# A change to a kernel

A Trainium2 kernel in Tile. Each change is traced through the code before it is run; then its result is given, and at the end why.

## The inputs

From the reference program:

~~~python
D_MODEL = 1024
BATCH = 1
SEQ = 256
DEPTH = 2
ROPE_THETA = 10000.0
LN_EPS = 1e-5
ATT_GROUPS = ((128, 1), (512, 4), (2048, 16))
ATT_HEADS_PER_GROUP = 4
ATT_HEADS = ATT_HEADS_PER_GROUP * len(ATT_GROUPS)
ATT_HEAD_DIM = 128
ATT_BLOCK = 128
ATT_OUT = ATT_HEADS_PER_GROUP * ATT_HEAD_DIM
LRU_WIDTH = D_MODEL
LRU_BLOCKS = 16
LRU_BLOCK_DIM = LRU_WIDTH // LRU_BLOCKS
CONV_WIDTH = 4
LRU_C = 8.0
RET_HEADS = 4
RET_DK = 256
RET_DV = 256
RET_CHUNK = 128
PEER_HEADS = 8
PEER_NKEYS = 128
PEER_EXPERTS = PEER_NKEYS * PEER_NKEYS
PEER_QDIM = 256
PEER_TOPK = 16
PEER_BLOCK = 128
DEEPNORM_ALPHA = (2 * DEPTH) ** 0.25
DEEPNORM_BETA = (8 * DEPTH) ** -0.25
IN_SPLITS = (ATT_HEADS * ATT_HEAD_DIM,) * 3 + (LRU_WIDTH,) * 2 + (RET_HEADS * RET_DK, RET_HEADS * RET_DK, RET_HEADS * RET_DV, RET_HEADS * RET_DV) + (D_MODEL,) * 3
D_IN = sum(IN_SPLITS)
BR_SPLITS = (ATT_OUT, LRU_WIDTH, RET_HEADS * RET_DV)
D_BR = sum(BR_SPLITS)
~~~

The reference program's inputs, by name, type and shape:

~~~text
x: float32 [1, 256, 1024]
w_in: float32 [2, 1024, 13824]
conv_w: float32 [2, 4, 1024]
conv_b: float32 [2, 1024]
lru_wa: float32 [2, 16, 64, 64]
lru_ba: float32 [2, 1024]
lru_wx: float32 [2, 16, 64, 64]
lru_bx: float32 [2, 1024]
lru_lambda: float32 [2, 1024]
w_branch: float32 [2, 2560, 1024]
w_out: float32 [2, 1024, 1024]
ln1_g: float32 [2, 1024]
ln1_b: float32 [2, 1024]
peer_wq: float32 [2, 1024, 2048]
peer_k1: float32 [2, 8, 128, 128]
peer_k2: float32 [2, 8, 128, 128]
peer_u: float32 [2, 16384, 1024]
peer_v: float32 [2, 16384, 1024]
ln2_g: float32 [2, 1024]
ln2_b: float32 [2, 1024]
~~~

## The kernel

This version passes the check below. Parts that the changes do not touch are left out, as marked.

~~~python
import math
from contextlib import ExitStack
import numpy as np
import concourse.bass as bass
import concourse.tile as tile
from concourse import mybir
from concourse._compat import with_exitstack
from concourse.masks import make_identity
F32 = mybir.dt.float32
F32R = mybir.dt.float32r
F16 = mybir.dt.float16
U32 = mybir.dt.uint32
AF = mybir.ActivationFunctionType
ALU = mybir.AluOpType
AX = mybir.AxisListType
S = 256
D = 1024
P = 128
KT = D // P
LAYERS = 2
NK = 128
H = 8
TOPK = 16
ALPHA = (2 * LAYERS) ** 0.25
EPS = 1e-5
NEG = -1e30
GSCALE = 2.0 ** 15
DILS = (1, 4, 16)
WINS = (128, 512, 2048)
OFF = {}
_o = 0
for _n, _w in (("aq", 1536), ("ak", 1536), ("av", 1536), ("lx", 1024), ("lg", 1024), ("rq", 1024),
               ("rk", 1024), ("rv", 1024), ("rg", 1024), ("ga", 1024), ("gb", 1024), ("gc", 1024)):
    OFF[_n] = _o
    _o += _w
def att_cols(name, g, p, part):
    base = OFF[name]
    cols = []
    for i in range(2):
        head = 4 * g + 2 * p + i
        cols += [base + head * 128 + part * 64 + c for c in range(64)]
    return cols
def plan():
    jobs = []
    for ct in range(8):
# ... lines 46 to 54 left out
    for hp in range(2):
# ... lines 56 to 63 left out
    for ct in range(8):
# ... lines 65 to 78 left out
    for ct in range(16):
# ... lines 80 to 88 left out
    def cols(w, c):
        return w[:, c].reshape(-1, P, len(c)).transpose(1, 0, 2)
    rng = np.arange
    for i, job in enumerate(jobs):
        dst = out[i]
# ... lines 94 to 123 left out
def tables():
    def rope(dim):
        inv = 10000.0 ** (-np.arange(0, dim, 2, dtype=np.float32) / np.float32(dim))
        ang = (np.arange(S, dtype=np.float32)[:, None] * inv.astype(np.float32)[None, :]).astype(np.float32)
        return np.cos(ang).astype(np.float32).T, np.sin(ang).astype(np.float32).T
# ... lines 129 to 137 left out
    mask = np.concatenate([np.concatenate([x[:P, :P], x[P:, :]], 1) for x in m], 1)
    dec = np.zeros((P, 4, 384), np.float32)
# ... lines 140 to 146 left out
    iota = np.broadcast_to(np.arange(P, dtype=np.float16)[None], (P, P))
# ... lines 148 to 150 left out
def build(ctx: ExitStack, tc: tile.TileContext, I, out, layers=LAYERS, dbg=None):
    nc = tc.nc
    mm = nc.tensor.matmul
    ctx.enter_context(tc.manual_schedule())
    cp = ctx.enter_context(tc.tile_pool(name="cp", bufs=1))
    st = ctx.enter_context(tc.tile_pool(name="st", bufs=2))
    ps = ctx.enter_context(tc.tile_pool(name="ps", bufs=2, space=bass.MemoryType.PSUM))
    ident = cp.tile([P, P], F32, name="ident")
    iota = cp.tile([P, P], F16, name="iota")
    par = cp.tile([P, LAYERS, 8, 8], F32, name="par")
    csp = cp.tile([P, LAYERS, 8], F32, name="csp")
    mhalf = cp.tile([P, 2], F32, name="mhalf")
    xh = cp.tile([P, KT, S], F32R, name="xh")
    xl = cp.tile([P, KT, S], F32R, name="xl")
    uid = [0]
    def nm(s):
        uid[0] += 1
        return f"{s}_{uid[0]}"
    def mmps():
        return ps.tile([P, 512], F32, tag="mm", name=nm("mm"), bufs=2)
    def sideps():
        return ps.tile([P, 512], F32, tag="side", name=nm("side"), bufs=2)
    def accps():
        return ps.tile([P, 512], F32, tag="acc", name=nm("acc"), bufs=4)
    def dump(name, ap):
        if dbg is not None and name in dbg:
            nc.sync.dma_start(dbg[name], ap)
    LA = 2
    RB = 4
    plan1 = plan()
    allj = [(l, j) for l in range(layers) for j in plan1]
    raws = {}
    parts = {}
    state = {"raw": 0, "split": 0}
    def on_pool(j):
        k = j[0]
        if k == "Q":
            return j[1] % 2 == 0
        if k == "U":
            return j[1] % 2 == 0 if j[1] < 64 else j[1] % 4 != 0
        if k == "V":
            return j[1] % 8 != 0 if j[1] < 64 else j[1] % 4 == 0
        return False
    def issue_raw():
        c = state["raw"]
        l, cc = divmod(c, len(plan1))
        raw = st.tile([P, 1024], F32, tag="raw", name=nm("raw"), bufs=RB)
        nc.sync.dma_start(raw, I["ws"][l, cc])
        raws[c] = raw
        state["raw"] += 1
    def ensure_split(i):
        while state["split"] <= min(i, len(allj) - 1):
            n = state["split"]
            while state["raw"] < min(n + RB, len(allj)):
                issue_raw()
            raw = raws.pop(n)
            h = st.tile([P, 1024], F32R, tag="wh", name=nm("wh"), bufs=LA + 1)
            lo = st.tile([P, 1024], F32R, tag="wl", name=nm("wl"), bufs=LA + 1)
            nc.scalar.copy(h, raw)
            eng = nc.gpsimd if on_pool(allj[n][1]) else nc.vector
            eng.tensor_tensor(lo, raw, h[:].bitcast(F32), op=ALU.subtract)
            parts[n] = (h, lo)
            state["split"] += 1
    side = {}
    multi = {"topk", "g"}
    credit = {}
    def add_side(cls, g):
        side.setdefault(cls, []).append(g)
        return g
    def step(cls):
        q = side[cls]
        while q:
            try:
                return next(q[0])
            except StopIteration:
                q.pop(0)
        return None
    def pump(b):
        for cls in list(side):
            if cls not in multi:
                step(cls)
                continue
            credit[cls] = min(credit.get(cls, 0.0) + b, b + 2.0)
            while credit[cls] > 0:
                c = step(cls)
                if c is None:
                    break
                credit[cls] -= c
    def drain(cls, g=None):
        q = side.get(cls, [])
        while q and (g is None or g in q):
            step(cls)
    def mm_t(o, h, lo, mh, ml, n=KT, base=0, koff=0):
        for k in range(n):
            w = h[:, base + k * P:base + (k + 1) * P]
            mm(o, lhsT=w, rhs=mh[:, koff + k, :], start=(k == 0), stop=False)
            mm(o, lhsT=w, rhs=ml[:, koff + k, :], start=False, stop=False)
        for k in range(n):
            mm(o, lhsT=lo[:, base + k * P:base + (k + 1) * P], rhs=mh[:, koff + k, :], start=False,
               stop=(k == n - 1))
    def mm_n(acc, h, lo, sh, sl, k2, last):
        for t in range(2):
            ts = slice(t * P, (t + 1) * P)
            for q in range(2):
                k = 2 * k2 + q
                first = k == 0
                mm(acc[t], lhsT=sh[:, k, ts], rhs=h[:, q * 512:(q + 1) * 512], start=first, stop=False)
                mm(acc[t], lhsT=sl[:, k, ts], rhs=h[:, q * 512:(q + 1) * 512], start=False, stop=False)
            for q in range(2):
                k = 2 * k2 + q
                mm(acc[t], lhsT=sh[:, k, ts], rhs=lo[:, q * 512:(q + 1) * 512], start=False,
                   stop=(last and q == 1))
    def split_from(h, lo, src):
        nc.scalar.copy(h, src)
        nc.vector.tensor_tensor(lo, src, h.bitcast(F32), op=ALU.subtract)
    def ln_part(t, n, acc, cx, X, sts):
        sl = X[:, t, n * 512:(n + 1) * 512]
        nc.vector.scalar_tensor_tensor(sl, sl, cx, acc, op0=ALU.mult, op1=ALU.add)
        nc.vector.bn_stats(sts[:, t, n, :], sl)
    def ln_tail(X, sts, eps, gb, pool, done):
        mv = pool.tile([P, 2, 2], F32, tag="lnmv", name=nm("lnmv"))
        v = pool.tile([P, 2, 2], F32, tag="lnv", name=nm("lnv"))
        for t in range(2):
            nc.vector.bn_aggr(mv[:, t, :], sts[:, t])
            nc.vector.tensor_scalar(v[:, t, 0:1], mv[:, t, 1:2], eps, None, op0=ALU.add)
            nc.gpsimd.tensor_tensor(v[:, t, 1:2], v[:, t, 0:1], mhalf[:, 0:1], op=ALU.pow)
        for t in range(2):
            x = X[:, t, :]
            nc.vector.scalar_tensor_tensor(x, x, mv[:, t, 0:1], gb[:, 0, :], op0=ALU.subtract, op1=ALU.mult)
            for n in range(2):
                y = X[:, t, n * 512:(n + 1) * 512]
                nc.vector.scalar_tensor_tensor(y, y, v[:, t, 1:2], gb[:, 1, n * 512:(n + 1) * 512],
                                               op0=ALU.mult, op1=ALU.add)
                nc.sync.dma_start(done[t * P:(t + 1) * P, n * 512:(n + 1) * 512], y)
                if done is out:
                    continue
                pt = sideps()
                for k in range(4):
                    nc.tensor.transpose(pt[:, k * P:(k + 1) * P], y[:, k * P:(k + 1) * P], ident)
                dst = slice(4 * n, 4 * n + 4)
                split_from(xh[:, dst, t * P:(t + 1) * P], xl[:, dst, t * P:(t + 1) * P],
                           pt.rearrange("p (k t) -> p k t", k=4))
    def load_gb(gb, names, l):
        for q, nme in enumerate(names):
            src = I[nme][l]
            nc.scalar.dma_start(gb[:, q, :], bass.AP(tensor=src.tensor, offset=src.offset, ap=[[0, P], [1, D]]))
    nc.vector.memset(mhalf, -0.5)
    with tc.tile_pool(name="init", bufs=1, reuse_waits="tile") as ip:
        x0 = [ip.tile([P, 2, S], F32, name=f"x0_{k}") for k in range(4)]
        for k in range(4):
            nc.scalar.dma_start(x0[k], I["xT"][:, 2 * k:2 * k + 2, :])
        while state["raw"] < RB:
            issue_raw()
        nc.scalar.dma_start(par, I["par"])
        nc.scalar.dma_start(iota, I["iota"])
        for k in range(4):
            split_from(xh[:, 2 * k:2 * k + 2, :], xl[:, 2 * k:2 * k + 2, :], x0[k])
            if k == 0:
                ensure_split(0)
    make_identity(nc, ident)
    def init_lru(ip):
        def T(n):
            return ip.tile([P, LAYERS, 8], F32, tag="i" + n, name=n)
        lam, ab, u, den, s1, s2, acc = [T(n) for n in ("lam", "ab", "u", "den", "s1", "s2", "accp")]
        nc.vector.tensor_scalar(lam, par[:, :, :, 7], -1.0, None, op0=ALU.mult)
        nc.vector.tensor_tensor(ab, lam, par[:, :, :, 7], op=ALU.min)
        nc.scalar.activation(u, ab, AF.Exp)
        nc.vector.tensor_scalar(par[:, :, :, 5:7], par[:, :, :, 5:7], 0.5, None, op0=ALU.mult)
        nc.vector.tensor_scalar(den, u, 2.0, None, op0=ALU.add)
        nc.vector.reciprocal(den, den)
        nc.vector.tensor_tensor(s1, u, den, op=ALU.mult)
        nc.vector.tensor_tensor(s2, s1, s1, op=ALU.mult)
        nc.vector.tensor_scalar(acc, s2, 1.0 / 17.0, 1.0 / 15.0, op0=ALU.mult, op1=ALU.add)
        yield 0
        for k in (13, 11, 9, 7, 5, 3, 1):
            nc.vector.tensor_tensor(acc, acc, s2, op=ALU.mult)
            nc.vector.tensor_scalar(acc, acc, 1.0 / k, None, op0=ALU.add)
        yield 0
        nc.vector.tensor_tensor(acc, acc, s1, op=ALU.mult)
        nc.vector.tensor_scalar(acc, acc, 2.0, None, op0=ALU.mult)
        nc.vector.tensor_scalar(lam, lam, 0.0, None, op0=ALU.max)
        nc.vector.tensor_tensor(acc, acc, lam, op=ALU.add)
        nc.vector.tensor_scalar(csp, acc, -2.0, None, op0=ALU.mult)
        yield 0
    J = {"i": 0}
    def run(jobs, body, budget):
        for job in jobs:
            i = J["i"]
            assert allj[i][1] == job, (allj[i], job)
            ensure_split(i + LA)
            h, lo = parts.pop(i)
            post = body(job, h, lo)
            pump(budget)
            if post is not None:
                post()
            J["i"] += 1
    def mixer(l, mp, xdram, xnext):
        rope = mp.tile([P, 4, S], F32, name=nm("rope"), tag="rope")
        mask = mp.tile([P, 1152], F32, name=nm("mask"), tag="cst")
        wg = mp.tile([P, 2, 8, P], F32, name=nm("wg"), tag="L8", bufs=7)
        nc.scalar.dma_start(wg, I["wgate"][l])
        nc.scalar.dma_start(rope, I["rope"])
        nc.scalar.dma_start(mask, I["mask"])
        if l == 0:
            add_side("lru", init_lru(mp))
        def L8(shape=(P, 8, S), dt=F32):
            return mp.tile(list(shape), dt, tag="L8", name=nm("L8"), bufs=7)
        def w2():
            return mp.tile([P, 512], F32, tag="w2", name=nm("w2"), bufs=6)
        def pr(ct, k):
            return par[:, l, ct, k:k + 1]
        tT = L8()
        gi = L8()
        V = {}
        def lru1(c, lx):
            xcs = []
            for q in range(2):
                ct = 2 * c + q
                src = lx[:, q * S:(q + 1) * S]
                xc = mp.tile([P, S], F32, tag="xc", name=nm("xc"), bufs=3)
                nc.vector.tensor_scalar(xc, src, pr(ct, 3), pr(ct, 4), op0=ALU.mult, op1=ALU.add)
                for k in (2, 1, 0):
                    sh = 3 - k
# ... lines 374 to 390 left out
        def lru2():
# ... lines 392 to 394 left out
            for q in range(4):
                c = slice(2 * q, 2 * q + 2)
                nc.vector.tensor_scalar(sq[:, c, :], tT[:, c, :], -1.0, 1e-33, op0=ALU.mult, op1=ALU.max)
                nc.vector.tensor_scalar(inv[:, c, :], tT[:, c, :], -1.0, 1.0, op0=ALU.mult, op1=ALU.add)
            yield 2.4
            nc.scalar.activation(sq, sq, AF.Sqrt)
            for c in range(8):
                nc.vector.reciprocal(inv[:, c, :], inv[:, c, :])
                nc.gpsimd.tensor_tensor(gi[:, c, :], gi[:, c, :], sq[:, c, :], op=ALU.mult)
                nc.gpsimd.tensor_tensor(gi[:, c, :], gi[:, c, :], inv[:, c, :], op=ALU.mult)
                yield 1.7
            for c in range(8):
                nc.vector.scalar_tensor_tensor(tT[:, c, :], tT[:, c, :], 1.0, inv[:, c, :], op0=ALU.add, op1=ALU.mult)
                nc.vector.tensor_tensor_scan(sq[:, c, :], tT[:, c, :], gi[:, c, :], 0.0, ALU.mult, ALU.add)
                yield 0.8
            dump(f"h{l}", sq)
        def body_lx(job, h, lo):
            ct = job[2]
            q = ct % 2
            if q == 0:
                V["p"] = mmps()
            pt = V["p"]
            mm_t(pt[:, q * S:(q + 1) * S], h, lo, xh, xl)
            def post():
                lx = w2()
                nc.scalar.copy(lx, pt)
                add_side("lru", lru1(ct // 2, lx))
                if ct == 7:
                    V["lru2"] = add_side("lru", lru2())
            return post if q else None
        jobs = [j for j in plan1]
        pos = [0]
        def take(n):
            r = jobs[pos[0]:pos[0] + n]
            pos[0] += n
            return r
        run(take(8), body_lx, 1.4)
        avs = {}
        def body_av(job, h, lo):
            g, k2 = job[2], job[3]
            if k2 == 0:
                V["acc"] = [accps(), accps()]
            acc = V["acc"]
            mm_n(acc, h, lo, xh, xl, k2, k2 == 3)
            def post():
                a = mp.tile([P, 2, 512], F32, tag="r4", name=nm("av"), bufs=5)
                for t in range(2):
                    nc.scalar.copy(a[:, t, :], acc[t])
                avs[g] = a
            return post if k2 == 3 else None
        run(take(12), body_av, 1.4)
        def rope_qk(pt, dst, c, s):
            src = pt.rearrange("p (a t) -> p a t", a=2)
            t1 = w2()
            t2 = w2()
            t1v = t1.rearrange("p (a t) -> p a t", a=2)
            t2v = t2.rearrange("p (a t) -> p a t", a=2)
            nc.vector.tensor_tensor(t1v, src, rope[:, c:c + 1, :].to_broadcast([P, 2, S]), op=ALU.mult)
            nc.vector.tensor_tensor(t2v, src, rope[:, s:s + 1, :].to_broadcast([P, 2, S]), op=ALU.mult)
            nc.gpsimd.tensor_tensor(dst[:, 0, :], t1[:, 0:S], t2[:, S:2 * S], op=ALU.subtract)
            nc.gpsimd.tensor_tensor(dst[:, 1, :], t2[:, 0:S], t1[:, S:2 * S], op=ALU.add)
        yaT = mp.tile([P, 2, 4, S], F32R, tag="yaT", name=nm("yaT"))
        SM = {}
        def scores(g, p, qk):
            yield 0
            if g == 0:
                for i in range(2):
                    SM[p, i] = mp.tile([P, 3, 384], F32, tag="sm", name=nm("sm"), bufs=2)
            pts = [sideps(), sideps()]
            for qt in range(2):
                nk = P * (qt + 1)
                for part in range(2):
                    for i in range(2):
                        o = slice(64 * i, 64 * i + 64)
                        mm(pts[i][:, qt * P:qt * P + nk], lhsT=qk[o, 0, part, qt * P:(qt + 1) * P],
                           rhs=qk[o, 1, part, :nk], start=(part == 0), stop=(part == 1))
            for i in range(2):
                nc.vector.scalar_tensor_tensor(SM[p, i][:, g, :], pts[i][:, :384], 128.0 ** -0.5,
                                               mask[:, g * 384:(g + 1) * 384], op0=ALU.mult, op1=ALU.add)
            yield 1.0
        def att(p):
            mxs = []
            for i in range(2):
                sm = SM[p, i]
                mx = mp.tile([P, 4], F32, tag="mx", name=nm("mx"), bufs=4)
                mxs.append(mx)
                sl = (sm[:, :, 0:P], sm[:, :, P:384])
                for qt in range(2):
                    nc.vector.tensor_reduce(mx[:, qt:qt + 1], sl[qt], axis=AX.XY, op=ALU.max, negate=True)
                for qt in range(2):
                    nc.scalar.activation(sl[qt], sl[qt], AF.Exp, bias=mx[:, qt:qt + 1],
                                         accum_out=mx[:, 2 + qt:3 + qt])
            yield 1.2
            for i in range(2):
                sm, mx = SM[p, i], mxs[i]
                sl = (sm[:, :, 0:P], sm[:, :, P:384])
                nc.vector.reciprocal(mx[:, 2:4], mx[:, 2:4])
                for qt in range(2):
                    nc.vector.tensor_scalar(sl[qt], sl[qt], mx[:, 2 + qt:3 + qt], None, op0=ALU.mult)
            yield 0.9
            for i in range(2):
                n = 2 * p + i
                p0 = mp.tile([P, 3, S], F32, tag="p0", name=nm("p0"))
                p1 = mp.tile([P, 3, P], F32, tag="p1", name=nm("p1"))
                for c0, dst in ((0, p0[:, :, 0:P]), (P, p0[:, :, P:S]), (2 * P, p1)):
                    pt = sideps()
                    for g in range(3):
                        nc.tensor.transpose(pt[:, g * P:(g + 1) * P], SM[p, i][:, g, c0:c0 + P], ident)
                    nc.scalar.copy(dst, pt[:, :384].rearrange("p (g t) -> p g t", g=3))
                    if c0:
                        yield 0.5
                po = sideps()
                for g in range(3):
# ... lines 508 to 512 left out
        def body_att(job, h, lo):
            name, (g, p, part) = job[1], job[2]
            if part == 0:
                V["p"] = mmps()
            pt = V["p"]
            mm_t(pt[:, part * S:(part + 1) * S], h, lo, xh, xl)
            def post():
                k = int(name == "ak")
                if k == 0:
                    V["qk"] = mp.tile([P, 2, 2, S], F32, tag="qk", name=nm("qk"), bufs=2)
                rope_qk(pt, V["qk"][:, k], 0, 1)
                if k:
                    add_side("att", scores(g, p, V["qk"]))
                    if g == 2:
                        V["att"] = add_side("att", att(p))
            return post if part else None
        run(take(24), body_att, 1.4)
        ych = L8(dt=F32R)
        ycl = L8(dt=F32R)
        def ret(h, qk, rv, sg):
            yield 0
            dec = V["dec"]
            hc = slice((h % 2) * 256, (h % 2) * 256 + 256)
            pt = sideps()
            for part in range(2):
                mm(pt[:, 0:S], lhsT=qk[:, 1, part, 0:P], rhs=qk[:, 0, part, :], start=(part == 0), stop=(part == 1))
            for part in range(2):
                mm(pt[:, S:S + P], lhsT=qk[:, 1, part, P:S], rhs=qk[:, 0, part, P:S], start=(part == 0),
                   stop=(part == 1))
            sT = mp.tile([P, 384], F32, tag="sT", name=nm("sT"), bufs=2)
            nc.vector.tensor_tensor(sT, pt[:, :384], dec[:, h, :], op=ALU.mult)
            yield 0.6
            pr2 = sideps()
            mm(pr2[:, 0:S], lhsT=sT[:, 0:P], rhs=rv[:, 0, hc], start=True, stop=True)
            mm(pr2[:, S:2 * S], lhsT=sT[:, P:S], rhs=rv[:, 0, hc], start=True, stop=False)
            mm(pr2[:, S:2 * S], lhsT=sT[:, S:S + P], rhs=rv[:, 1, hc], start=False, stop=True)
            sx = mp.tile([P, 2, 6], F32, tag="sx", name=nm("sx"), bufs=2)
            mv = mp.tile([P, 2, 2], F32, tag="mv", name=nm("mv"), bufs=2)
            rs = mp.tile([P, 4], F32, tag="rs", name=nm("rs"), bufs=2)
            for t in range(2):
                nc.vector.bn_stats(sx[:, t, :], pr2[:, t * S:(t + 1) * S])
                nc.vector.bn_aggr(mv[:, t, :], sx[:, t, :])
            nc.vector.tensor_scalar(rs[:, 0:2], mv[:, :, 1], EPS, 4.0, op0=ALU.add, op1=ALU.mult)
            nc.gpsimd.tensor_tensor(rs[:, 2:4], rs[:, 0:2], mhalf, op=ALU.pow)
            yc = mp.tile([P, 2, S], F32, tag="yc", name=nm("yc"), bufs=2)
            for t in range(2):
                nc.vector.scalar_tensor_tensor(yc[:, t, :], pr2[:, t * S:(t + 1) * S], mv[:, t, 0:1], sg[:, t, hc],
                                               op0=ALU.subtract, op1=ALU.mult)
            yield 1.8
            for t in range(2):
                nc.scalar.activation(yc[:, t, :], yc[:, t, :], AF.Copy, scale=rs[:, 2 + t:3 + t])
            yield 0.1
            pt2 = sideps()
            for v in range(2):
                for t in range(2):
                    nc.tensor.transpose(pt2[:, (2 * v + t) * P:(2 * v + t + 1) * P], yc[:, t, v * P:(v + 1) * P], ident)
            d = slice(2 * h, 2 * h + 2)
            split_from(ych[:, d, :], ycl[:, d, :], pt2.rearrange("p (v t) -> p v t", v=2))
            yield 0.6
        def body_ret(job, h, lo):
            name = job[1]
            if name in ("rv", "rg"):
                hp, k2 = job[2], job[3]
                if k2 == 0:
                    V["acc"] = [accps(), accps()]
                acc = V["acc"]
                mm_n(acc, h, lo, xh, xl, k2, k2 == 3)
                def post_n():
                    if name == "rg" and hp == 0:
                        drain("att")
                        V["dec"] = mp.tile([P, 4, 384], F32, name=nm("dec"), tag="cst")
                        nc.sync.dma_start(V["dec"], I["dec"])
                    a = mp.tile([P, 2, 512], F32, tag="r4", name=nm("r4"), bufs=5)
                    V[name] = a
                    for t in range(2):
                        if name == "rv":
                            nc.scalar.copy(a[:, t, :], acc[t])
                        else:
                            th = w2()
                            nc.scalar.activation(th, acc[t], AF.Tanh, scale=0.5)
                            nc.vector.scalar_tensor_tensor(a[:, t, :], th, 1.0, acc[t], op0=ALU.add, op1=ALU.mult)
                return post_n if k2 == 3 else None
            hd, part = divmod(job[2], 2)
            if part == 0:
                V["p"] = mmps()
            pt = V["p"]
            mm_t(pt[:, part * S:(part + 1) * S], h, lo, xh, xl)
            def post():
                k = int(name == "rk")
                if k == 0:
                    V["qk"] = mp.tile([P, 2, 2, S], F32, tag="qk", name=nm("qk"), bufs=2)
                rope_qk(pt, V["qk"][:, k], 2, 3)
                if k:
                    add_side("ret", ret(hd, V["qk"], V["rv"], V["rg"]))
# ... lines 607 to 618 left out
            def post():
                ge = w2()
                nc.scalar.activation(ge, pt, AF.Gelu)
                d = slice(ct - 1, ct + 1)
                hv = V["h"][:, d, :]
                nc.vector.tensor_tensor(hv, hv, ge.rearrange("p (a t) -> p a t", a=2), op=ALU.mult)
                split_from(ybh[:, d, :], ybl[:, d, :], hv)
# ... lines 626 to 629 left out
        def body_bc(job, h, lo):
# ... lines 631 to 639 left out
            def post():
                tg = mp.tile([P, S], F32, tag="tg", name=nm("tg"), bufs=2)
                nc.scalar.activation(tg, pt[:, 0:S], AF.Tanh, scale=0.5)
                if b == "b":
                    nc.vector.scalar_tensor_tensor(mg[:, dt, :], tg, 1.0, pt[:, S:2 * S], op0=ALU.add, op1=ALU.mult)
                    return
                nc.vector.scalar_tensor_tensor(tg, tg, 1.0, pt[:, S:2 * S], op0=ALU.add, op1=ALU.mult)
                nc.vector.tensor_tensor(mg[:, dt, :], mg[:, dt, :], tg, op=ALU.add)
                split_from(V["mh"][:, dt, :], V["ml"][:, dt, :], mg[:, dt, :])
# ... lines 649 to 657 left out
                def post_g():
                    V["tga"] = w2()
                    nc.scalar.activation(V["tga"], pt, AF.Tanh, scale=0.5)
# ... lines 661 to 664 left out
            def post():
                d = slice(2 * job[2], 2 * job[2] + 2)
                tmp = V["tga"]
                nc.vector.scalar_tensor_tensor(tmp, tmp, 1.0, pa, op0=ALU.add, op1=ALU.mult)
                nc.gpsimd.tensor_tensor(mg[:, d, :], mg[:, d, :], tmp.rearrange("p (a t) -> p a t", a=2), op=ALU.add)
# ... lines 670 to 674 left out
        X = L8((P, 2, D))
# ... lines 676 to 678 left out
        gb = L8((P, 2, D))
# ... lines 680 to 682 left out
        sts = mp.tile([P, 2, 2, 6], F32, tag="lnst", name=nm("lnst"))
        def body_o(job, h, lo):
            n, k2 = job[1], job[2]
            if k2 == 0:
                for t in range(2):
                    V["o"][t][n] = accps()
            mm_n([V["o"][0][n], V["o"][1][n]], h, lo, V["mh"], V["ml"], k2, k2 == 3)
            def post():
                for t in range(2):
                    ln_part(t, n, V["o"][t][n], 2.0 * ALPHA, X, sts)
            return post if k2 == 3 else None
# ... lines 694 to 698 left out
    def peer(l, jobs, pp, ra, xdram, xnext):
        pos = [0]
        def take(n):
            r = jobs[pos[0]:pos[0] + n]
            pos[0] += n
            return r
        V = {}
        ring = {}
        idxT = pp.tile([P, 4, S], F16, tag="idxT", name=nm("idxT"))
        tp = tc.alloc_tile_pool(name=nm("tp"), bufs=1, reuse_waits="tile")
        qTs = [tp.tile([P, 8, S], F32, tag="q8", name=nm("qT"), bufs=2) for _ in range(2)]
        kk = tp.tile([P, 2, 8, P], F32, tag="kk", name=nm("kk"))
        nc.scalar.dma_start(kk, I["keys"][l])
        v12 = tp.tile([P, 2, 2, 8, 16], F32, tag="v12", name=nm("v12"))
        i12 = tp.tile([P, 2, 2, 8, 16], U32, tag="i12", name=nm("i12"))
        cv = tp.tile([P, 2, 8, 16], F32, tag="cv", name=nm("cv"))
        ci = tp.tile([P, 2, 8, 16], U32, tag="ci", name=nm("ci"))
        def topk(v, ix, src, n, tag):
            wk = tp.tile([P, n], F32, tag=tag, name=nm(tag), bufs=2)
            nc.vector.max(v[:, 0:8], src)
            nc.vector.max_index(ix[:, 0:8], v[:, 0:8], src)
            nc.vector.match_replace(wk, v[:, 0:8], src, -3.0e38)
            nc.vector.max(v[:, 8:16], wk)
            nc.vector.max_index(ix[:, 8:16], v[:, 8:16], wk)
        def qscore(h):
            if h not in V["q"] or ("sc", h) in V:
                return
            pt = sideps()
            for t in range(2):
                for hf in range(2):
                    o = (2 * t + hf) * P
                    mm(pt[:, o:o + P], lhsT=qTs[h // 4][:, 2 * (h % 4) + hf, t * P:(t + 1) * P],
                       rhs=kk[:, hf, h, :], start=True, stop=True)
            V["sc", h] = tp.tile([P, 512], F32, tag="sc", name=nm("sc"), bufs=2)
            nc.scalar.copy(V["sc", h], pt)
        def head(h):
            qscore(h)
            for t in range(2):
                for hf in range(2):
                    o = (2 * t + hf) * P
                    topk(v12[:, t, hf, h, :], i12[:, t, hf, h, :], V["sc", h][:, o:o + P], P, "wk")
                    yield 1.0
                cand = tp.tile([P, 16, 16], F32, tag="cand", name=nm("cand"), bufs=2)
                nc.gpsimd.tensor_tensor(cand, v12[:, t, 0, h, :, None].to_broadcast([P, 16, 16]),
                                        v12[:, t, 1, h, None, :].to_broadcast([P, 16, 16]), op=ALU.add)
                if t == 1:
                    qscore(h + 1)
                topk(cv[:, t, h, :], ci[:, t, h, :], cand.rearrange("p a b -> p (a b)"), 256, "wk2")
                yield 1.7
        def finish():
            e = tp.tile([P, 2, 8, 16], F32, tag="e", name=nm("e"))
            sm = tp.tile([P, 2, 8], F32, tag="esum", name=nm("esum"))
            nc.vector.tensor_tensor(e, cv, cv[:, :, :, 0:1].to_broadcast([P, 2, 8, 16]), op=ALU.subtract)
            nc.scalar.activation(e, e, AF.Exp)
            yield 0.4
            a = tp.tile([P, 2, 2, 128], U32, tag="ab", name=nm("ab"))
            cf = ci.rearrange("p t h k -> p t (h k)")
            nc.vector.tensor_scalar(a[:, :, 0, :], cf, 4, None, op0=ALU.logical_shift_right)
            nc.vector.tensor_scalar(a[:, :, 1, :], cf, 15, None, op0=ALU.bitwise_and)
            af = tp.tile([P, 2, 2, 8, 16], F16, tag="af", name=nm("af"))
            nc.vector.tensor_copy(af, a.rearrange("p t f (h k) -> p t f h k", h=8))
            xf = tp.tile([P, 2, 2, 8, 16], F16, tag="xf", name=nm("xf"))
            nc.vector.tensor_copy(xf, i12)
            yield 1.6
            nc.vector.tensor_reduce(sm, e, axis=AX.X, op=ALU.add)
            nc.vector.reciprocal(sm, sm)
            nc.vector.tensor_scalar(sm, sm, GSCALE, None, op0=ALU.mult)
            nc.vector.tensor_tensor(e, e, sm[:, :, :, None].to_broadcast([P, 2, 8, 16]), op=ALU.mult)
            yield 0.9
            sel = tp.tile([P, 2, 2, 128], F32, tag="sel", name=nm("sel"))
            prev = None
            for t in range(2):
                for hf in range(2):
                    eq = tp.tile([P, 8, 16, 16], F16, tag="q8", name=nm("eq"), bufs=2)
                    sh = [P, 8, 16, 16]
                    nc.vector.tensor_tensor(eq, af[:, t, hf, :, :, None].to_broadcast(sh),
                                            iota[:, None, None, 0:16].to_broadcast(sh), op=ALU.is_equal)
                    nc.gpsimd.tensor_tensor(eq, eq, xf[:, t, hf, :, None, :].to_broadcast(sh), op=ALU.mult)
                    yield 2.2
                    if prev is not None:
                        nc.vector.tensor_reduce(prev[0], prev[1], axis=AX.X, op=ALU.add)
                        yield 2.2
                    prev = (sel[:, t, hf, :], eq.rearrange("p h k j -> p (h k) j"))
            nc.vector.tensor_reduce(prev[0], prev[1], axis=AX.X, op=ALU.add)
            dump(f"cv{l}", cv)
            dump(f"sel{l}", sel)
            dump(f"e{l}", e)
            yield 4.5
            pt = sideps()
            for t in range(2):
                for hf in range(2):
                    nc.tensor.transpose(pt[:, (2 * hf + t) * P:(2 * hf + t + 1) * P], sel[:, t, hf, :], ident)
            nc.scalar.copy(idxT[:, 0:2, :], pt.rearrange("p (f t) -> p f t", f=2))
            pg = sideps()
            for t in range(2):
                nc.tensor.transpose(pg[:, t * P:(t + 1) * P], e[:, t].rearrange("p h k -> p (h k)"), ident)
            nc.scalar.copy(idxT[:, 2, :], pg[:, :S])
            nc.vector.tensor_tensor(idxT[:, 3, :], pg[:, :S], idxT[:, 2, :], op=ALU.subtract)
            yield 0.4
        def body_q(job, h, lo):
            ct = job[1]
            q = ct % 2
            if q == 0:
                V["p"] = mmps()
            pt = V["p"]
            mm_t(pt[:, q * S:(q + 1) * S], h, lo, xh, xl)
            def post():
                nc.scalar.copy(qTs[ct // 8][:, ct % 8 - 1:ct % 8 + 1, :], pt.rearrange("p (a t) -> p a t", a=2))
                V["q"].add(ct // 2)
                add_side("topk", head(ct // 2))
            return post if q else None
        V["q"] = set()
        run(take(16), body_q, 2.0)
        add_side("topk", finish())
        def gbuild(hf):
            sh2 = [P, 8, P]
            sh = [P, 8, 64]
            def onehots(b):
                tk = slice(8 * b, 8 * b + 8)
                B = pp.tile(sh2, F16, tag="ohB", name=nm("ohB"), bufs=2)
                A = pp.tile([P, 2, 8, 64], F16, tag="ohA", name=nm("ohA"), bufs=2)
                eq = pp.tile(sh, F16, tag="ohE", name=nm("ohE"), bufs=1)
                nc.vector.tensor_tensor(B, iota[:, None, :].to_broadcast(sh2),
                                        idxT[:, 1, tk, None].to_broadcast(sh2), op=ALU.is_equal)
                nc.vector.tensor_tensor(eq, iota[:, None, 64 * hf:64 * hf + 64].to_broadcast(sh),
                                        idxT[:, 0, tk, None].to_broadcast(sh), op=ALU.is_equal)
                nc.vector.tensor_tensor(A[:, 0], eq, idxT[:, 2, tk, None].to_broadcast(sh), op=ALU.mult)
                nc.vector.tensor_tensor(A[:, 1], eq, idxT[:, 3, tk, None].to_broadcast(sh), op=ALU.mult)
                return A, B
            nb = S // 8
            cur = onehots(0)
            yield 2.9
            for b in range(nb):
                nxt = onehots(b + 1) if b + 1 < nb else None
                A, B = cur
                pg = sideps()
                for k in range(8):
                    mm(pg[:, 64 * k:64 * k + 64], lhsT=B[:, k, :], rhs=A[:, 0, k, :], start=True, stop=False)
                    mm(pg[:, 64 * k:64 * k + 64], lhsT=B[:, k, :], rhs=A[:, 1, k, :], start=False, stop=True)
                pv = pg.rearrange("p (k i) -> p i k", k=8)
                for s in range(4):
                    r = ring[4 * hf + s][:, :, 8 * b:8 * b + 8]
                    nc.vector.scalar_tensor_tensor(r, pv[:, 16 * s:16 * s + 16, :], 1.0 / GSCALE, r,
                                                   op0=ALU.mult, op1=ALU.mult)
                cur = nxt
                yield 3.8
        def body_u(job, h, lo):
            j = job[1]
            s, i = divmod(j, 16)
            if i == 0:
                pool = ra if s < 4 else V["rb"]
                ring[s] = pool.tile([P, 16, S], F32, tag="ring", name=nm("ring"), bufs=4)
            q = j % 2
            if q == 0:
                V["p"] = mmps()
            pt = V["p"]
            mm_t(pt[:, q * S:(q + 1) * S], h, lo, xh, xl)
            def post():
                nc.scalar.activation(ring[s][:, i - 1:i + 1, :], pt.rearrange("p (a t) -> p a t", a=2), AF.Gelu)
            return post if q else None
        run(take(64), body_u, 2.0)
        drain("topk")
        tp.release()
        V["rb"] = tc.alloc_tile_pool(name=nm("rb"), bufs=4, reuse_waits="tile")
        add_side("g", gbuild(0))
        run(take(64), body_u, 2.4)
        drain("g")
        add_side("g", gbuild(1))
        V["y"] = [[accps(), accps()], [accps(), accps()]]
        acts = {}
        def act_prep(j2):
            if j2 * 2 >= 128 or j2 in acts:
                return
            s, i = divmod(2 * j2, 16)
            a = pp.tile([P, 2, 2, S], F32R, tag="act", name=nm("act"), bufs=2)
            split_from(a[:, 0], a[:, 1], ring[s][:, i:i + 2, :])
            acts[j2] = a
        def vmm(j, t, n, h, lo):
            a = acts[j // 2]
            q = j % 2
            ts = slice(t * P, (t + 1) * P)
            for x, (w, part) in enumerate(((h, 0), (lo, 0), (h, 1))):
                mm(V["y"][t][n], lhsT=a[:, part, q, ts], rhs=w[:, n * 512:(n + 1) * 512],
                   start=(j == 0 and x == 0), stop=(j == 127 and x == 2))
        def vjob(j, t, h, lo):
            a = acts[j // 2]
            q = j % 2
            ts = slice(t * P, (t + 1) * P)
            for x, (w, part) in enumerate(((h, 0), (lo, 0), (h, 1))):
                for n in range(2):
                    mm(V["y"][t][n], lhsT=a[:, part, q, ts], rhs=w[:, n * 512:(n + 1) * 512],
                       start=(j == 0 and x == 0), stop=False)
        held = {}
        act_prep(0)
        def body_v(job, h, lo):
# ... lines 894 to 896 left out
            if j < 126:
                for t in range(2):
                    vjob(j, t, h, lo)
                if j == 100:
                    X = ra.tile([P, 2, D], F32, tag="ring", name=nm("X"), bufs=4)
                    gb = ra.tile([P, 2, D], F32, tag="ring", name=nm("gb2"), bufs=4)
                    nc.scalar.dma_start(X, xdram)
                    load_gb(gb, ("ln2_g", "ln2_b"), l)
                    V["X"], V["gb"] = X, gb
            elif j == 126:
                held[j] = (h, lo)
            else:
                sts = pp.tile([P, 2, 2, 6], F32, tag="lnst", name=nm("lnst"))
# ... lines 910 to 912 left out
                        vmm(126, t, n, *held[126])
                        vmm(127, t, n, h, lo)
                        ln_part(t, n, V["y"][t][n], ALPHA, V["X"], sts)
            def post():
                act_prep(j // 2 + 1)
            return post if j % 2 == 0 else None
        run(take(128), body_v, 2.4)
        ln_tail(V["X"], V["sts"], EPS, V["gb"], pp, xnext)
        V["rb"].release()
    dp = ctx.enter_context(tc.tile_pool(name="dp", bufs=1, space=bass.MemoryType.DRAM))
    xd = [dp.tile([S, D], F32, name=f"xd{k}") for k in range(2 * layers - 1)]
    def nat(ap):
        return ap.rearrange("(t p) d -> p t d", p=P)
    for l in range(layers):
        with tc.tile_pool(name=nm("mp"), bufs=1, reuse_waits="tile") as mp:
            src = I["xN"] if l == 0 else nat(xd[2 * l - 1])
            rest = mixer(l, mp, src, xd[2 * l])
        with tc.tile_pool(name=nm("pp"), bufs=1, reuse_waits="tile") as pp, \
                tc.tile_pool(name=nm("ra"), bufs=4, reuse_waits="tile") as ra:
            peer(l, rest, pp, ra, nat(xd[2 * l]), out if l == layers - 1 else xd[2 * l + 1])
def inputs_for(x, w_in, conv_w, conv_b, lru_wa, lru_ba, lru_wx, lru_bx, lru_lambda, w_branch, w_out,
               ln1_g, ln1_b, peer_wq, peer_k1, peer_k2, peer_u, peer_v, ln2_g, ln2_b):
    f = lambda a: np.ascontiguousarray(np.asarray(a))
    x = f(x)[0]
    A = {}
# ... lines 938 to 946 left out
    wg = np.zeros((LAYERS, P, 2, 8, P), np.float32)
# ... lines 948 to 954 left out
        A[n] = f(a)
    A["rope"], A["mask"], A["dec"], A["iota"] = tables()
    return A
def kernel(**inputs):
    import concourse.bacc as _bacc
    from concourse.bass_utils import run_bass_kernel_spmd as _run
    nc = _bacc.Bacc("TRN2", target_bir_lowering=False, num_devices=1)
    A = inputs_for(**inputs)
    I = {k: nc.dram_tensor("in_" + k, a.shape, mybir.dt.from_np(a.dtype), kind="ExternalInput").ap()
         for k, a in A.items()}
    out = nc.dram_tensor("out_0_dram", (S, D), F32, kind="ExternalOutput").ap()
    with tile.TileContext(nc) as tc:
        build(tc, I, out)
    r = _run(nc, [{"in_" + k: a for k, a in A.items()}], core_ids=[0])
    return r.results[0]["out_0_dram"].reshape(1, S, D)
~~~

## The check

Each version is built for the chip and then run in the instruction-level simulator with its race detector on. The run must end, and the outputs must be finite and agree with the reference within bounds. A version can fail by a data race, a semaphore race, a deadlock, NaN or inf, wrong values, a read of memory that it has not written, or a refusal by the build. The simulator fills memory that was never written with NaN and refuses most reads of bytes that still belong to an earlier tile. Tile gives a tile its slot at its first write; tiles of one tag take their slots in the order in which the code first writes them, while other ready work may be reordered; a deadlock over slots is found when the kernel is built.

## Change 1, to the kernel above

~~~diff
--- before.py
+++ after.py
@@ -182,23 +182,29 @@
     raws = {}
     parts = {}
     state = {"raw": 0, "split": 0}
-    def on_pool(j):
+    def pool_cols(j):
         k = j[0]
+        if k == "T" and j[1] == "lx":
+            return 512 if j[2] < 2 else 0
+        if k == "T" and j[1] in ("aq", "ak"):
+            return 640 if j[2][1] == 0 else 256
         if k == "Q":
-            return j[1] % 2 == 0
+            return 768 if j[1] < 2 else 512
         if k == "U":
-            return j[1] % 2 == 0 if j[1] < 64 else j[1] % 4 != 0
+            return 512 if j[1] < 64 else 768
         if k == "V":
-            return j[1] % 8 != 0 if j[1] < 64 else j[1] % 4 == 0
-        return False
-    def issue_raw():
+            return 896 if j[1] < 64 else 256
+        return 0
+    def issue_raw(pieces=1):
         c = state["raw"]
         l, cc = divmod(c, len(plan1))
         raw = st.tile([P, 1024], F32, tag="raw", name=nm("raw"), bufs=RB)
-        nc.sync.dma_start(raw, I["ws"][l, cc])
+        w = 1024 // pieces
+        for q in range(pieces):
+            nc.sync.dma_start(raw[:, q * w:(q + 1) * w], I["ws"][l, cc, :, q * w:(q + 1) * w])
         raws[c] = raw
         state["raw"] += 1
-    def ensure_split(i):
+    def ensure_split(i, pieces=1):
         while state["split"] <= min(i, len(allj) - 1):
             n = state["split"]
             while state["raw"] < min(n + RB, len(allj)):
@@ -206,9 +212,19 @@
             raw = raws.pop(n)
             h = st.tile([P, 1024], F32R, tag="wh", name=nm("wh"), bufs=LA + 1)
             lo = st.tile([P, 1024], F32R, tag="wl", name=nm("wl"), bufs=LA + 1)
-            nc.scalar.copy(h, raw)
-            eng = nc.gpsimd if on_pool(allj[n][1]) else nc.vector
-            eng.tensor_tensor(lo, raw, h[:].bitcast(F32), op=ALU.subtract)
+            w = 1024 // pieces
+            for q in range(pieces):
+                c = slice(q * w, (q + 1) * w)
+                nc.scalar.copy(h[:, c], raw[:, c])
+            if pieces == 1:
+                pc = 1024 - pool_cols(allj[n][1])
+                cuts = [(nc.vector, 0, pc), (nc.gpsimd, pc, 1024)]
+            else:
+                cuts = [(nc.vector, q * w, (q + 1) * w) for q in range(pieces)]
+            for eng, c0, c1 in cuts:
+                if c1 > c0:
+                    c = slice(c0, c1)
+                    eng.tensor_tensor(lo[:, c], raw[:, c], h[:, c].bitcast(F32), op=ALU.subtract)
             parts[n] = (h, lo)
             state["split"] += 1
     side = {}
@@ -248,6 +264,13 @@
         for k in range(n):
             mm(o, lhsT=lo[:, base + k * P:base + (k + 1) * P], rhs=mh[:, koff + k, :], start=False,
                stop=(k == n - 1))
+    def mm_t2(o, h, lo, mh, ml):
+        for f in range(2):
+            for w in (h, lo):
+                for k in range(4 * f, 4 * f + 4):
+                    mm(o, lhsT=w[:, k * P:(k + 1) * P], rhs=mh[:, k, :], start=(k == 0 and w is h), stop=False)
+        for k in range(KT):
+            mm(o, lhsT=h[:, k * P:(k + 1) * P], rhs=ml[:, k, :], start=False, stop=(k == KT - 1))
     def mm_n(acc, h, lo, sh, sl, k2, last):
         for t in range(2):
             ts = slice(t * P, (t + 1) * P)
@@ -263,6 +286,7 @@
     def split_from(h, lo, src):
         nc.scalar.copy(h, src)
         nc.vector.tensor_tensor(lo, src, h.bitcast(F32), op=ALU.subtract)
+    LNE = nc.gpsimd
     def ln_part(t, n, acc, cx, X, sts):
         sl = X[:, t, n * 512:(n + 1) * 512]
         nc.vector.scalar_tensor_tensor(sl, sl, cx, acc, op0=ALU.mult, op1=ALU.add)
@@ -274,22 +298,36 @@
             nc.vector.bn_aggr(mv[:, t, :], sts[:, t])
             nc.vector.tensor_scalar(v[:, t, 0:1], mv[:, t, 1:2], eps, None, op0=ALU.add)
             nc.gpsimd.tensor_tensor(v[:, t, 1:2], v[:, t, 0:1], mhalf[:, 0:1], op=ALU.pow)
-        for t in range(2):
-            x = X[:, t, :]
-            nc.vector.scalar_tensor_tensor(x, x, mv[:, t, 0:1], gb[:, 0, :], op0=ALU.subtract, op1=ALU.mult)
-            for n in range(2):
-                y = X[:, t, n * 512:(n + 1) * 512]
-                nc.vector.scalar_tensor_tensor(y, y, v[:, t, 1:2], gb[:, 1, n * 512:(n + 1) * 512],
-                                               op0=ALU.mult, op1=ALU.add)
-                nc.sync.dma_start(done[t * P:(t + 1) * P, n * 512:(n + 1) * 512], y)
-                if done is out:
-                    continue
-                pt = sideps()
+        def part(n, t):
+            return X[:, t, n * 512:(n + 1) * 512]
+        def centre(eng, n, t):
+            eng.scalar_tensor_tensor(part(n, t), part(n, t), mv[:, t, 0:1], gb[:, 0, n * 512:(n + 1) * 512],
+                                     op0=ALU.subtract, op1=ALU.mult)
+        pts = {}
+        def scale(n, t):
+            y = part(n, t)
+            nc.vector.scalar_tensor_tensor(y, y, v[:, t, 1:2], gb[:, 1, n * 512:(n + 1) * 512],
+                                           op0=ALU.mult, op1=ALU.add)
+            nc.sync.dma_start(done[t * P:(t + 1) * P, n * 512:(n + 1) * 512], y)
+            if done is not out:
+                pt = pts[n, t] = accps()
                 for k in range(4):
                     nc.tensor.transpose(pt[:, k * P:(k + 1) * P], y[:, k * P:(k + 1) * P], ident)
+        def store(n, t):
+            if done is not out:
                 dst = slice(4 * n, 4 * n + 4)
                 split_from(xh[:, dst, t * P:(t + 1) * P], xl[:, dst, t * P:(t + 1) * P],
-                           pt.rearrange("p (k t) -> p k t", k=4))
+                           pts[n, t].rearrange("p (k t) -> p k t", k=4))
+        for t in range(2):
+            centre(LNE, 1, t)
+        for t in range(2):
+            centre(nc.vector, 0, t)
+        for n in range(2):
+            for t in range(2):
+                scale(n, t)
+        for n in range(2):
+            for t in range(2):
+                store(n, t)
     def load_gb(gb, names, l):
         for q, nme in enumerate(names):
             src = I[nme][l]
@@ -297,16 +335,20 @@
     nc.vector.memset(mhalf, -0.5)
     with tc.tile_pool(name="init", bufs=1, reuse_waits="tile") as ip:
         x0 = [ip.tile([P, 2, S], F32, name=f"x0_{k}") for k in range(4)]
-        for k in range(4):
-            nc.scalar.dma_start(x0[k], I["xT"][:, 2 * k:2 * k + 2, :])
+        warm = ip.tile([P, 1], F32, name="warm")
+        nc.scalar.activation(warm, mhalf[:, 0:1], AF.Tanh)
+        nc.sync.dma_start(x0[0], I["xT"][:, 0:2, :])
+        issue_raw(2)
+        for k in range(1, 4):
+            nc.sync.dma_start(x0[k], I["xT"][:, 2 * k:2 * k + 2, :])
         while state["raw"] < RB:
             issue_raw()
-        nc.scalar.dma_start(par, I["par"])
-        nc.scalar.dma_start(iota, I["iota"])
-        for k in range(4):
+        nc.sync.dma_start(par, I["par"])
+        nc.sync.dma_start(iota, I["iota"])
+        split_from(xh[:, 0:2, :], xl[:, 0:2, :], x0[0])
+        ensure_split(0, 2)
+        for k in range(1, 4):
             split_from(xh[:, 2 * k:2 * k + 2, :], xl[:, 2 * k:2 * k + 2, :], x0[k])
-            if k == 0:
-                ensure_split(0)
     make_identity(nc, ident)
     def init_lru(ip):
         def T(n):
@@ -348,9 +390,6 @@
         rope = mp.tile([P, 4, S], F32, name=nm("rope"), tag="rope")
         mask = mp.tile([P, 1152], F32, name=nm("mask"), tag="cst")
         wg = mp.tile([P, 2, 8, P], F32, name=nm("wg"), tag="L8", bufs=7)
-        nc.scalar.dma_start(wg, I["wgate"][l])
-        nc.scalar.dma_start(rope, I["rope"])
-        nc.scalar.dma_start(mask, I["mask"])
         if l == 0:
             add_side("lru", init_lru(mp))
         def L8(shape=(P, 8, S), dt=F32):
@@ -414,7 +453,10 @@
             if q == 0:
                 V["p"] = mmps()
             pt = V["p"]
-            mm_t(pt[:, q * S:(q + 1) * S], h, lo, xh, xl)
+            (mm_t2 if ct == 0 else mm_t)(pt[:, q * S:(q + 1) * S], h, lo, xh, xl)
+            for c, dst, src in ((0, wg, I["wgate"][l]), (2, rope, I["rope"]), (4, mask, I["mask"])):
+                if c == ct:
+                    nc.sync.dma_start(dst, src)
             def post():
                 lx = w2()
                 nc.scalar.copy(lx, pt)
@@ -484,7 +526,7 @@
                 for qt in range(2):
                     nc.scalar.activation(sl[qt], sl[qt], AF.Exp, bias=mx[:, qt:qt + 1],
                                          accum_out=mx[:, 2 + qt:3 + qt])
-            yield 1.2
+                yield 1.2
             for i in range(2):
                 sm, mx = SM[p, i], mxs[i]
                 sl = (sm[:, :, 0:P], sm[:, :, P:384])
@@ -530,8 +572,12 @@
         ych = L8(dt=F32R)
         ycl = L8(dt=F32R)
         def ret(h, qk, rv, sg):
+            if "dec" not in V:
+                drain("att")
+                V["dec"] = mp.tile([P, 4, 384], F32, name=nm("dec"), tag="cst")
+                nc.scalar.dma_start(V["dec"], I["dec"])
+            dec = V["dec"]
             yield 0
-            dec = V["dec"]
             hc = slice((h % 2) * 256, (h % 2) * 256 + 256)
             pt = sideps()
             for part in range(2):
@@ -578,10 +624,6 @@
                 acc = V["acc"]
                 mm_n(acc, h, lo, xh, xl, k2, k2 == 3)
                 def post_n():
-                    if name == "rg" and hp == 0:
-                        drain("att")
-                        V["dec"] = mp.tile([P, 4, 384], F32, name=nm("dec"), tag="cst")
-                        nc.sync.dma_start(V["dec"], I["dec"])
                     a = mp.tile([P, 2, 512], F32, tag="r4", name=nm("r4"), bufs=5)
                     V[name] = a
                     for t in range(2):
@@ -773,8 +815,12 @@
                     sh = [P, 8, 16, 16]
                     nc.vector.tensor_tensor(eq, af[:, t, hf, :, :, None].to_broadcast(sh),
                                             iota[:, None, None, 0:16].to_broadcast(sh), op=ALU.is_equal)
-                    nc.gpsimd.tensor_tensor(eq, eq, xf[:, t, hf, :, None, :].to_broadcast(sh), op=ALU.mult)
                     yield 2.2
+                    xb = xf[:, t, hf, :, None, :].to_broadcast(sh)
+                    for hh in range(0, 8, 4):
+                        eng = nc.gpsimd if hh else nc.vector
+                        eng.tensor_tensor(eq[:, hh:hh + 4], eq[:, hh:hh + 4], xb[:, hh:hh + 4], op=ALU.mult)
+                    yield 1.1
                     if prev is not None:
                         nc.vector.tensor_reduce(prev[0], prev[1], axis=AX.X, op=ALU.add)
                         yield 2.2
@@ -801,14 +847,14 @@
             if q == 0:
                 V["p"] = mmps()
             pt = V["p"]
-            mm_t(pt[:, q * S:(q + 1) * S], h, lo, xh, xl)
+            (mm_t2 if ct == 0 else mm_t)(pt[:, q * S:(q + 1) * S], h, lo, xh, xl)
             def post():
                 nc.scalar.copy(qTs[ct // 8][:, ct % 8 - 1:ct % 8 + 1, :], pt.rearrange("p (a t) -> p a t", a=2))
                 V["q"].add(ct // 2)
                 add_side("topk", head(ct // 2))
             return post if q else None
         V["q"] = set()
-        run(take(16), body_q, 2.0)
+        run(take(16), body_q, 1.6)
         add_side("topk", finish())
         def gbuild(hf):
             sh2 = [P, 8, P]
@@ -856,12 +902,12 @@
             def post():
                 nc.scalar.activation(ring[s][:, i - 1:i + 1, :], pt.rearrange("p (a t) -> p a t", a=2), AF.Gelu)
             return post if q else None
-        run(take(64), body_u, 2.0)
+        run(take(64), body_u, 1.6)
         drain("topk")
         tp.release()
         V["rb"] = tc.alloc_tile_pool(name=nm("rb"), bufs=4, reuse_waits="tile")
         add_side("g", gbuild(0))
-        run(take(64), body_u, 2.4)
+        run(take(64), body_u, 2.2)
         drain("g")
         add_side("g", gbuild(1))
         V["y"] = [[accps(), accps()], [accps(), accps()]]
@@ -916,7 +962,7 @@
             def post():
                 act_prep(j // 2 + 1)
             return post if j % 2 == 0 else None
-        run(take(128), body_v, 2.4)
+        run(take(128), body_v, 2.15)
         ln_tail(V["X"], V["sts"], EPS, V["gb"], pp, xnext)
         V["rb"].release()
     dp = ctx.enter_context(tc.tile_pool(name="dp", bufs=1, space=bass.MemoryType.DRAM))
~~~

### Trace

1. Hunks in order.
- `pool_cols` replaces `on_pool`; `issue_raw(pieces)` cuts the `raw` DMA by columns; `ensure_split` cuts `h` by columns on ScalarE and `lo` by columns over VectorE and GpSimd. Tags raw, wh, wl.
- `mm_t2`: a new matmul order into a half of an "mm" tile.
- `LNE = nc.gpsimd`; `ln_tail` is split into `centre`, `scale`, `store`; the transposes move from tag "side" to tag "acc".
- init: new tile `warm`; the `x0`, `par`, `iota` loads move to the sync queue; the first split runs in two pieces.
- mixer: the `wg`, `rope`, `mask` loads move into `body_lx` at ct 0, 2, 4.
- `att`: `yield 1.2` moves inside the `i` loop.
- The `dec` load and `drain("att")` move from `post_n` into `ret` (tag "cst").
- `finish`: the `eq` multiply is cut by head over two engines.
- `body_q` uses `mm_t2` at ct 0; four budgets change.

2. Column cuts. Do they cover `lo`? With pieces 1, `pc = 1024 - pool_cols`: values 512, 384, 768, 256, 128 or 1024. VectorE writes 0:pc, GpSimd pc:1024, and `if c1 > c0` drops the empty cut at pc 1024. With pieces 2, w = 512: cuts 0:512 and 512:1024 on VectorE. All GpSimd operands are SBUF. `j[2][1]` is `p` from `name, (g, p, part) = job[1], job[2]`; `j[2]` for "lx" is `ct`. The tag letter "T" is set in `plan`, left out; a letter other than "T", "Q", "U" or "V" returns 0, a full VectorE split. All 1024 columns are written in every case.

3. Init order. `issue_raw(2)` fills `raws[0]` and sets `state["raw"]` to 1; the `while` issues 1, 2, 3. `ensure_split(0, 2)` finds `state["raw"]` = 4 = min(0+4, ..) and pops raw 0. Four raw tiles fit `RB = 4`. `warm` reads `mhalf[:, 0:1]`, written by `nc.vector.memset(mhalf, -0.5)` two lines up. Nothing waits on a slot here.

4. `mm_t2`. f=0: `h` k 0..3, `lo` k 0..3 against `mh`; f=1: the same for k 4..7; then `h` against `ml`, k 0..7. That is 24 matmuls, the terms of `mm_t`: h·mh, lo·mh, h·ml. `start` holds only at k 0 with `w is h`, the first issued. At q=1 `mm_t` starts columns 256:512 of the same bank; the Trainium skill, page "PSUM — Partial Sum Buffer", states that a first matmul clears the written-bits of the bank and leaves the data. The q=0 group has ended by then, so its sums survive.

5. Moved constant loads. Is `wg` written before its first read? `lru1` is first added in `post` of ct 1 and first stepped in `pump` of ct 2; the `wg` DMA is traced at ct 0. `rope` is first read in `rope_qk`, `mask` in `scores`, both from the `take(24)` run, after ct 2 and ct 4. Tag "L8" has 7 slots; the `wg` write still comes before the `lru1` steps that use `tT` and `gi`. The gate lines of `lru1` are left out.

6. `att` yield. Class "att" is not in `multi`, so `pump` gives it one step per job; each `att(p)` gains one step. Between the two halves nothing is held in PSUM; `mx` has 4 slots for 2 tiles per call. Tag "sm" has 2 slots: `SM[1, i]` is written by `scores(0, 1, ..)`, which sits behind `att(0)` in the same list if `plan` orders p outermost. Tag "qk" has 2 slots: a delayed `scores` could be traced after a third `qk` is written, and the job order that decides it is left out. This stays a possibility, not a finding.

7. Removed block in `post_n`. With it goes `drain("att")` before the "rg" tile of tag "r4". That tag has 5 slots: `avs[0..2]`, `rv`, `rg` for hp 0 make five. A sixth, `rv` of hp 1, needs the `avs` readers traced first. `ret(0)` is added after the first "rk" and its first step drains "att". `dec` takes the one "cst" slot after the last `scores` read of `mask`, since the drain precedes it. `V` is new per `mixer` call, so layer 1 reloads `dec`. `step("att")` inside `step("ret")` touches another list. The first `dec` read follows `yield 0`, after the DMA is traced.

8. `finish`. `eq[:, 0:4]` on VectorE and `eq[:, 4:8]` on GpSimd, each [128, 4, 16, 16] against `xb[:, hh:hh + 4]`; both read the `is_equal` result and the later `tensor_reduce` reads both halves. Two `eq` tiles are live, matching `bufs=2`. The smaller budgets delay "g": `drain("g")` closes `gbuild(0)`; `gbuild(1)` costs 2.9 + 32 × 3.8 = 124.5, and 2.15 × 62 = 133 is offered before `act_prep(32)` in `post` of j 62, the first read of `ring[4]` outside `gbuild(1)`. After the first V pump the cap `b + 2.0` does not bind while steps remain, and lines 894 to 896 are left out. The count suffices.

9. "acc" slots in `ln_tail`. Four tiles `V["o"][t][n]` (or `V["y"]`) fill the 4 slots; their last readers are the `ln_part` calls, traced before `ln_tail`. Four `pts` then take the freed slots, and `store` reads each after all four are written. The next `accps()` writer is traced after the stores. When `done is out`, no tile is taken. No cycle.

10. `centre` data. (n,t) = (1,0), (1,1), (0,0), (0,1) cover X once, with `gb[:, 0, n * 512:(n + 1) * 512]` matching. `mv` is written by `bn_aggr` above. `scale` follows on each part.

11. `centre(LNE, 1, t)` as an instruction. It expands to `nc.gpsimd.scalar_tensor_tensor(part, part, mv[:, t, 0:1], gb[...], op0=ALU.subtract, op1=ALU.mult)`: two tensor streams, a pointer scalar and two chained ALU operations. Memory is legal, all SBUF. Is the opcode legal on this engine? The Trainium skill, page "VectorE: DVE Perf Modes", names `scalar_tensor_tensor` among Vector instructions, whose chained ALU stages and pointer scalars fit this form. Its page "GPSIMD Engine Reference" says each Q7 core looks up an opcode in a table of kernels, and names `tensor_tensor`, `tensor_reduce`, `iota`, `memset`, `tensor_copy` and DMA; it neither lists nor forbids this one. Every printed GpSimd compute line otherwise is `tensor_tensor`. No line closes the suspicion, and the call is made unconditionally in every `ln_tail`, first at the end of layer 0's mixer.

12. Weighing. Steps 2 to 5 and 7 to 10 close on printed lines. Step 6 leaves a possible slot deadlock that depends on unseen order. Step 11 leaves an engine and opcode pairing with no support, met on every schedule and at build time, before any simulation. The forecast is a refusal by the build of `scalar_tensor_tensor` on GpSimd; if that opcode is accepted, a pass is the likelier outcome.

Verdict before the run: the build refuses it (chance of passing: 30 in 100).

### Result

The version was refused by the build.

~~~text
ValueError: I-4721: Engine Pool is invalid for TensorScalarPtr instruction. Must be DVE. A scalar_tensor_tensor runs only on the Vector engine (DVE), and the compiler refuses the program. Use nc.vector.scalar_tensor_tensor
  line 975, in build: rest = mixer(l, mp, src, xd[2 * l])
  line 738, in mixer: ln_tail(X, sts, 4.0 * EPS, gb, mp, xnext)
  line 322, in ln_tail: centre(LNE, 1, t)
  line 304, in centre: eng.scalar_tensor_tensor(part(n, t), part(n, t), mv[:, t, 0:1], gb[:, 0, n * 512:(n + 1) * 512],
~~~

## Trying a fix

Step 11 found this fault. I-4721 names Pool and TensorScalarPtr; lines 738, 322 and 304 lead from layer 0's `ln_tail` through `centre(LNE, 1, t)` to `scalar_tensor_tensor`. A GpSimd `tensor_tensor` pair keeps the offload; the other variable-engine lines already use `tensor_tensor`.

~~~diff
--- before.py
+++ after.py
@@ -320,5 +320,7 @@
                            pts[n, t].rearrange("p (k t) -> p k t", k=4))
         for t in range(2):
-            centre(LNE, 1, t)
+            x = part(1, t)
+            LNE.tensor_tensor(x, x, mv[:, t, 0:1].to_broadcast([P, 512]), op=ALU.subtract)
+            LNE.tensor_tensor(x, x, gb[:, 0, 512:1024], op=ALU.mult)
         for t in range(2):
             centre(nc.vector, 0, t)
~~~

Both instructions use an opcode that GpSimd already runs here, with SBUF operands only and the same fp32 order, subtract then multiply. No tile is added; `X` is updated in place as `gi` is. The main new risk is the broadcast of `mv` to 512 columns. The refusal may also have hidden the "qk" slot question of step 6, where the delayed `scores` rests on left-out lines. A pass is likelier. Chance of passing: 85 in 100.

The patched version passed the check.

The pass confirms that the build accepts the GpSimd `tensor_tensor` pair and that the outputs stay within bounds; the patched version was not run on a chip. It cures the fault and keeps the centring of columns 512 to 1023 on GpSimd. It gives up the single fused instruction for two per `t`. Setting `LNE` to `nc.vector` would be another place to mend, at the price of that offload.

## Why change 1 failed

The deciding rule comes from the message: a `scalar_tensor_tensor` runs only on the Vector engine, wherever its operands lie. The Trainium skill, page "VectorE: DVE Perf Modes", names the instruction among Vector instructions. Before the change the centring step was written as `nc.vector.scalar_tensor_tensor(x, x, mv[:, t, 0:1], gb[:, 0, :], ...)`, which fixed the permitted engine in the line itself.

On a chip. The build refuses this version, so no program exists and nothing reaches a chip.

The trace in hindsight. Step 11 decided it: it found the memory legal and questioned the engine. It rested on an inference, and the message supplied the rule.

Steps 3, 5, 8 and 12 hold false details, none of which bears on the refusal. Step 3 puts the `mhalf` memset two lines above the read for `warm`; it stands four lines above the activation. Step 5 has `lru1` first stepped in `pump` of ct 2; that holds for layer 1, but in layer 0 the three yields of `init_lru` take the pumps of ct 0 to 2, so `lru1` starts at ct 3. Step 8 counts 62 pumps; `post` of j 62 follows the pumps of j 0 to 62, which is 63 and offers 2.15 × 63 = 135.45. Step 12 says steps 2 to 5 and 7 to 10 close on printed lines, while steps 5, 7 and 8 lean on lines left out.

Step 6 also leaned on left-out lines, those of `plan` and `att`. The patched version differs from the failing one only in the two centring calls of `ln_tail` on GpSimd, so it keeps the moved `yield 1.2`, the `drain("att")` in `ret` and the smaller budgets. Its pass settles, for the build and the simulator, the "qk" slot doubt of step 6 and the "r4" count of step 7.

To carry over. When a change moves an instruction to another engine through a variable such as `LNE` or `eng`, expand each call and check the instruction against that engine as well as the memory of its operands.
